# A change to a kernel

A Trainium2 kernel in raw Bass. Each change is traced through the code before it is run; then its result is given, and at the end why.

## The inputs

From the reference program:

~~~python
D_MODEL = 1024
BATCH = 1
SEQ = 1024
DEPTH = 2
DEC_BATCH = 8
DEC_SEQ = 4
PAST_LEN = 8192
PAGE_SIZE = 128
N_MIXERS = 2
BRANCH = D_MODEL
HEAD_DIM = 128
N_HEADS = BRANCH // HEAD_DIM
HEAD_DK = HEAD_DIM
HEAD_DV = HEAD_DIM
CONV_W = 3
HGRN_CHUNK = 64
N_CONV_LAYERS = (DEPTH + 1) // 2
N_HGRN_LAYERS = DEPTH // 2
RMS_EPS = 1e-6
LOG_F_FLOOR = -20.0
kernel_name = "hybrid_shortconv_hgrn2_decode_step"
_drawn_inputs = setup_inputs
def setup_inputs(seed: int = 0) -> dict:
    key = jax.random.key(seed)
    ks = jax.random.split(key, 11)
    E = BRANCH
    return {
        "x_prompt": jax.random.normal(ks[0], (BATCH, SEQ, D_MODEL), jnp.float32),
        "x_sample": jax.random.normal(ks[1], (DEC_BATCH, DEC_SEQ, D_MODEL), jnp.float32),
        "state_conv": jax.random.normal(ks[2], (N_CONV_LAYERS, DEC_BATCH, CONV_W - 1, E), jnp.float32),
        "state_hgrn": 0.5 * jax.random.normal(ks[3], (N_HGRN_LAYERS, DEC_BATCH, N_HEADS, HEAD_DK, HEAD_DV), jnp.float32),
        "norm_pre": 1.0 + 0.05 * jax.random.normal(ks[4], (DEPTH, D_MODEL), jnp.float32),
        "w_in": jax.random.normal(ks[5], (DEPTH, D_MODEL, 4 * E), jnp.float32) * D_MODEL ** -0.5,
        "conv_w": jax.random.normal(ks[6], (N_CONV_LAYERS, CONV_W, E), jnp.float32) * CONV_W ** -0.5,
        "hgrn_lb_logits": 0.5 * jax.random.normal(ks[7], (N_HGRN_LAYERS, E), jnp.float32),
        "hgrn_onorm": 1.0 + 0.05 * jax.random.normal(ks[8], (N_HGRN_LAYERS, HEAD_DV), jnp.float32),
        "w_out": jax.random.normal(ks[9], (DEPTH, E, D_MODEL), jnp.float32) * E ** -0.5,
        "norm_post": 1.0 + 0.05 * jax.random.normal(ks[10], (DEPTH, D_MODEL), jnp.float32),
    }
def setup_inputs(seed=0):
    import zlib
    import numpy as np
    out = dict(_drawn_inputs(seed))
    spreads = {}
    factors = {}
    for name, (base, spread) in spreads.items():
        noise = np.random.default_rng([zlib.crc32(name.encode()), seed]).standard_normal(out[name].shape)
        drawn = base * np.exp(spread * noise) if base else spread * noise
        out[name] = __import__('jax').numpy.asarray(drawn.astype(out[name].dtype))
    for name, factor in factors.items():
        out[name] = (out[name] * factor).astype(out[name].dtype)
    return out
~~~

## The kernel

This version passes the check below. Parts that the changes do not touch are left out, as marked.

~~~python
from contextlib import ExitStack
import concourse.bass as bass
from concourse import mybir
F32 = mybir.dt.float32
F32R = mybir.dt.float32r
U8 = mybir.dt.uint8
ALU = mybir.AluOpType
ACT = mybir.ActivationFunctionType
AX = mybir.AxisListType
P = 128
D = 1024
KT = D // P
NP = 1024
NB, NS = 8, 4
NSAMP = NB * NS
T = NP + NSAMP
CH = T // 3
NCH = 3
CK = NP // P
EPS = 1e-6
F_FLOOR = 2.061153622438558e-09
QSCALE = float(P) ** -0.5
B4 = 4
LEVELS = (4, 8, 16, 32, 64)
MASKED = (4, 8, 16)
TT = CK + 1
HALF = D // 2
ORDER2 = (4, 0, 5, 1, 6, 2, 8, 3, 7)
PARTS = 4
class Events:
    def __init__(self, sem, names):
        self.sem, self.names = sem, list(names)
        self.index = {n: k for k, n in enumerate(self.names)}
        self.cursor = 0
    def now(self, name):
        assert self.names[self.cursor % len(self.names)] == name, (name, self.names[self.cursor % len(self.names)])
        self.cursor += 1
        return self.sem
    def at(self, round_, name):
        return round_ * len(self.names) + self.index[name] + 1
def build(nc, x_prompt, x_sample, state_conv, state_hgrn, norm_pre, w_in, conv_w, lb_logits, onorm,
          w_out, norm_post, y_prompt, y_sample, conv_p, conv_s, hgrn_p, hgrn_s):
    ctx = ExitStack()
    with ctx:
        def sb(name, shape, dt=F32):
            return ctx.enter_context(nc.sbuf_tensor(name, shape, dt))
        def sem(name):
            return ctx.enter_context(nc.semaphore(name))
        REG = 2 * KT * T
        reg_a = sb("reg_a", [P, REG], F32R)
        reg_b = sb("reg_b", [P, REG], F32R)
        wsplit = sb("wsplit", [P, 2, 2, KT, P], F32R)
        wraw = sb("wraw", [P, 2, KT, P])
        def halves(reg):
            return [reg[:, i * KT * T:(i + 1) * KT * T].rearrange("p (k t) -> p k t", k=KT) for i in range(2)]
        def wout_tile(reg, m):
            if m < 2:
                return [wsplit[:, m, i].rearrange("p k c -> p (k c)") for i in range(2)]
            at = 2 * (m - 2) * D
            return [reg[:, at + i * D:at + (i + 1) * D] for i in range(2)]
        ident = sb("ident", [P, P])
        cst = sb("cst", [P, 65])
        PRE, POST, CW, LBL, ONRM = 0, 2 * KT, 4 * KT, 7 * KT, 8 * KT
# ... lines 64 to 69 left out
        ARENA = 11744
# ... lines 71 to 73 left out
            def __init__(self, at=0):
                self.at = at
            def take(self, n):
                self.at += n
                assert self.at <= ARENA, self.at
                return arena[:, self.at - n:self.at]
# ... lines 80 to 93 left out
        UL = 2 + NP
# ... lines 95 to 111 left out
        STK = 3 * NSAMP
# ... lines 113 to 119 left out
        def rows_at(at):
            return arena[:, at:at + D]
        o_x = [rows_at(i * D) for i in range(3)]
        o_n = [rows_at((3 + i) * D) for i in range(2)]
        o_t = rows_at(5 * D + 224 + T)
        o_g = rows_at(8 * T + 64)
        o_tr = [rows_at(8 * T + 64 + (1 + i) * D) for i in range(2)]
        assert 8 * T + 64 + 3 * D <= ARENA
        def o_part(i, half):
            rows = (wraw[:, 0].rearrange("p k c -> p (k c)"), wraw[:, 1].rearrange("p k c -> p (k c)"), r_q, r_vr)[i]
            return rows[:, half * HALF:(half + 1) * HALF]
        bank = [ctx.enter_context(nc.psum_tensor(f"bank{i}", [P, 512], F32)) for i in range(8)]
        x1_dram = nc.dram_tensor("x1_scratch", (T, D), F32, kind="Internal").ap()
# ... lines 133 to 140 left out
        S_AN = Events(sem("start_act_norm"), ["sq", "sd"])
        S_AT = Events(sem("start_act_split"), ["hi"])
        S_DN = Events(sem("start_dve_norm"), ["rs", "xn"])
        S_DT = Events(sem("start_dve_split"), ["ta", "tb"])
        S_LO = Events(sem("start_dve_lo"), ["lo"])
        S_PE = Events(sem("start_pe"), ["ta", "tb"])
        eps_set = sem("eps_set")
        K_PE, K_DVE, K_ACT = sem("const_pe"), sem("const_dve"), sem("const_act")
        C_ACT = Events(sem("conv_act"), ["g0", "g1", "g2", "h0", "h1", "h2"])
        C_DVE = Events(sem("conv_dve"), ["st", "cw", "a0", "a1", "a2", "last", "o0", "o1", "o2", "l0", "l1", "l2"])
        tail_pe, tail_act = sem("state_pe"), sem("state_act")
        y_done, w_used, part_done, part_moved = sem("y_done"), sem("w_out_used"), sem("part_done"), sem("part_moved")
        A_PO = Events(sem("out_act"), ["s0", "s1", "sd1", "sq", "sd2"])
        V_PO = Events(sem("out_dve"), ["ms", "rs", "t0", "t1", "x1", "rs2", "xn"])
        P_TR = Events(sem("turn_pe"), ["ta", "tb"])
        V_TR = Events(sem("turn_dve"), ["ga", "gb", "lo"])
        A_TR = Events(sem("turn_act"), ["hi"])
        A_P2 = Events(sem("out2_act"), ["s0", "s1", "sd1"])
        V_P2 = Events(sem("out2_dve"), ["ms", "rs", "t0", "t1", "x"])
        V_Y = Events(sem("out2_sum"), ["y0", "y1"])
        q_sig, z_sig = sem("q_sig"), sem("z_sig")
        PR = Events(sem("rec_pe"), ["vt", "dg", "L4", "kst", "L8", "os", "L16", "us", "L32", "L64",
                                    "kt", "u", "o0", "o1"])
        VR = Events(sem("rec_dve"), ["lb", "v3", "qc", "k", "fa", "f", "tt", "rf", "rt", "q0", "q2", "q3", "k0", "k2", "k3",
                                     "vl", "vs", "am", "as", "w2", "u2", "qb", "k3c", "kl", "w4", "c4", "u4", "w8", "c8", "u8", "w16", "c16", "u16", "w32", "c32", "u32", "ss",
                                     "sn0", "snew", "w64", "c64", "u64"]
                    + [f"s{c}" for c in range(CK)] + ["r0", "r1", "rs", "rss", "on0", "on1", "ons"])
        AR = Events(sem("rec_act"), ["vh", "vt", "kts", "os", "sqs", "kt", "sq0", "sq1", "sd", "sds"])
# ... lines 169 to 173 left out
        stored = [sem(f"rows_stored{i}") for i in range(3)]
        cout = sem("conv_out")
        NW1, NW2, NW3 = 4 * KT, 5 * KT, 9 * KT
        G_IN2, G_OUT2 = 3 * NW1, 6 * NW1
        def wsrc(w, col):
            return w[:, bass.ds(col, P)].rearrange("(k p) c -> p k c", p=P)
        def emptied(n):
            return n + 1
        def bank_use(n):
            return n - KT
        MID = 6.5
        SPLIT_OUT = {4: (1, 2), 5: (3,), 6: (4,), 7: (5,), 8: (6, 7)}
        def rows_of(i):
            return P if i < CK else NSAMP
        FIRST = ((0, 0), (0, 1), (1, 0), (1, 1), (0, 2), (1, 2), (2, 0), (2, 1), (2, 2))
        block = ctx.enter_context(nc.Block())
        @block.sync
        def _(sp):
            def load_w(n, src, slot, half, guard=True):
                if guard:
                    sp.wait_ge(w_lo, n - 1)
                sp.dma_start(wraw[:, slot], src).then_inc(w_in_s[slot], 16)
            def load_input(i):
                r = rows_of(i)
                src = x_prompt[0, i * P:(i + 1) * P, :] if i < 8 else x_sample.rearrange("b s d -> (b s) d")
                sp.dma_start(st_x[i % 3][0:r, :], src).then_inc(x_in[i % 3], 16)
# ... lines 200 to 204 left out
            for i in range(9):
                if i >= 3:
                    sp.wait_ge(S_DN.sem, S_DN.at(i - 3, "xn"))
                if i:
                    load_input(i)
# ... lines 210 to 218 left out
            def wrows(w, k):
                return w[k * P:(k + 1) * P, :].rearrange("p (k c) -> p k c", k=KT)
            def x_rows(i, out):
                p, s = (y_prompt, y_sample) if out else (x_prompt, x_sample)
                return p[0, i * P:(i + 1) * P, :] if i < CK else s.rearrange("b s d -> (b s) d")
            def load_x(i):
                if i >= 3:
                    sp.wait_ge(V_PO.sem, V_PO.at(i - 3, "xn"))
                    sp.wait_ge(stored[i % 3], 16 * (i // 3))
                sp.dma_start(o_x[i % 3][0:rows_of(i), :], x_rows(i, False)).then_inc(xr_in[i % 3], 16)
            for k in range(KT):
                load_w(NW1 + k, wrows(w_out[0], k), k % 2, None)
# ... lines 231 to 236 left out
            sp.wait_ge(cout, 32)
            sp.dma_start(o_g, norm_post[0:1, :].broadcast_to([P, D])).then_inc(g_in, 16)
            QC, FC, VC, ZC = 0, D, 2 * D, 3 * D
            for i in range(TT):
                if i == 0:
# ... lines 242 to 244 left out
                    load_w(NW2 + 1, wsrc(w_in[1], QC), 1, None)
                sp.wait_ge(V_PO.sem, V_PO.at(i, "x1"))
                sp.dma_start(x1_dram[i * P:i * P + rows_of(i), :], o_x[i % 3][0:rows_of(i), :]).then_inc(stored[i % 3], 16)
                if i + 3 < TT:
                    load_x(i + 3)
# ... lines 250 to 256 left out
            for i in range(3):
                sp.wait_ge(stored[i], 48)
            sp.wait_ge(s0_out, KT * 16)
            sp.wait_ge(sp_out, KT * 16)
            sp.wait_ge(o_lo, KT)
            def load_x1(n):
                i = ORDER2[n]
                if n >= 3:
                    sp.wait_ge(stored[n % 3], 48 + 16 * (n // 3))
                sp.dma_start(o_x[n % 3][0:rows_of(i), :], x1_dram[i * P:i * P + rows_of(i), :]).then_inc(xr_in[n % 3], 16)
            load_x1(0)
            sp.dma_start(o_g, norm_post[1:2, :].broadcast_to([P, D])).then_inc(g_in, 16)
            load_x1(1)
            load_x1(2)
            for n in range(TT):
                i = ORDER2[n]
                sp.wait_ge(V_P2.sem, V_P2.at(n, "x"))
                sp.dma_start(x_rows(i, True), o_x[n % 3][0:rows_of(i), :]).then_inc(stored[n % 3], 16)
                if n + 3 < TT:
                    load_x1(n + 3)
            sp.wait_ge(cout, 32)
            for i in range(3):
                sp.wait_ge(stored[i], 96)
        @block.gpsimd
        def _(pool):
            pool.memset(ident[:, :], 0.0).then_inc(pool_ev.now("id0"), 1)
            pool.wait_ge(pool_ev.sem, pool_ev.at(0, "id0"))
            pool.affine_select(out=ident[:, :], in_=ident[:, :], compare_op=ALU.not_equal, fill=1.0, base=0,
                               pattern=[[-1, P]], channel_multiplier=1).then_inc(pool_ev.now("id"), 1)
            for i, m in enumerate(MASKED):
                scr = st_ms[:, 64 * i:64 * i + 64]
                v = scr.rearrange("p (b r) -> p b r", r=m)
                nb = 64 // m
                pool.memset(scr, 1.0).then_inc(pool_ev.now(f"m{m}a"), 1)
                pool.wait_ge(pool_ev.sem, pool_ev.at(0, f"m{m}a"))
                pool.affine_select(out=v, in_=v, compare_op=ALU.is_ge, fill=0.0, base=0,
                                   pattern=[[-2 * m, nb], [0, m]], channel_multiplier=1).then_inc(pool_ev.now(f"m{m}b"), 1)
                pool.wait_ge(pool_ev.sem, pool_ev.at(0, f"m{m}b"))
                pool.affine_select(out=v, in_=v, compare_op=ALU.is_ge, fill=0.0, base=m - 1,
                                   pattern=[[2 * m, nb], [0, m]], channel_multiplier=-1).then_inc(pool_ev.now(f"m{m}c"), 1)
            for g in range(3):
                own = bmask[g * NSAMP:(g + 1) * NSAMP, :]
                pool.memset(own, 1.0).then_inc(pool_ev.now(f"b{g}a"), 1)
                pool.wait_ge(pool_ev.sem, pool_ev.at(0, f"b{g}a"))
                pool.affine_select(out=own, in_=own, compare_op=ALU.is_ge, fill=0.0, base=0,
                                   pattern=[[-NS, NB]], channel_multiplier=1).then_inc(pool_ev.now(f"b{g}b"), 1)
                pool.wait_ge(pool_ev.sem, pool_ev.at(0, f"b{g}b"))
                pool.affine_select(out=own, in_=own, compare_op=ALU.is_ge, fill=0.0, base=NS - 1,
                                   pattern=[[NS, NB]], channel_multiplier=-1).then_inc(pool_ev.now(f"b{g}c"), 1)
            pool.wait_ge(pool_ev.sem, pool_ev.at(0, "b2c"))
            pool.memset(mask4[:, :], 1.0).then_inc(pool_ev.now("d0"), 1)
            pool.wait_ge(pool_ev.sem, pool_ev.at(0, "d0"))
            v = mask4[:, :].rearrange("p (b r) -> p b r", r=B4)
            pool.affine_select(out=v, in_=v, compare_op=ALU.is_ge, fill=0.0, base=0,
                               pattern=[[-B4, P // B4], [0, B4]], channel_multiplier=1).then_inc(pool_ev.now("d1"), 1)
            pool.wait_ge(pool_ev.sem, pool_ev.at(0, "d1"))
            pool.affine_select(out=v, in_=v, compare_op=ALU.is_ge, fill=0.0, base=0,
                               pattern=[[B4, P // B4], [1, B4]], channel_multiplier=-1).then_inc(pool_ev.now("d2"), 1)
            pool.memset(r_qb[:, :], 0.0).then_inc(pool_ev.now("qb0"), 1)
            def spread_v(h):
                pool.wait_ge(VR.sem, VR.at(h, "vs"))
                pool.tensor_tensor(kv_stk[0:STK, 0:NB * P].rearrange("p (b v) -> p b v", b=NB),
                                   v_stk[0:STK, :].bitcast(F32).unsqueeze(1).broadcast_to([STK, NB, P]),
                                   bmask[0:STK, :].unsqueeze(2).broadcast_to([STK, NB, P]),
                                   ALU.mult).then_inc(pool_rec, 1)
            spread_v(0)
            with pool.Fori(1, KT) as h:
                spread_v(h)
        @block.tensor
        def _(pe):
# ... lines 327 to 338 left out
            def turn_input(i):
                r = rows_of(i)
                pe.wait_ge(S_DN.sem, S_DN.at(i, "xn"))
                if i >= 2:
                    pe.wait_ge(S_DT.sem, S_DT.at(i - 2, "tb"))
                for half in range(2):
                    for k in range(4):
                        kk = half * 4 + k
                        mm = nc.tensor.transpose(bank[pairs[i % 2][half]][:, k * P:k * P + r],
                                                 st_n[i % 2][0:r, kk * P:(kk + 1) * P], ident[0:r, 0:r])
                    mm.then_inc(S_PE.now("ta" if half == 0 else "tb"), 1)
            def group(b, w, src, c, use, mid=None):
                pe.wait_ge(bank_free[b], emptied(use))
                for k in range(KT):
                    if mid and k == KT // 2:
                        mid()
                    rhs = [s[:, k, c * CH:(c + 1) * CH] for s in src]
                    for i, (wi, hi) in enumerate(((0, 0), (1, 0), (0, 1))):
                        mm = nc.tensor.matmul(bank[b][:, 0:CH], w[wi][:, k, :], rhs[hi],
                                              start=(k == 0 and i == 0), stop=(k == KT - 1 and i == 2))
                mm.then_inc(proj_done, 1)
            def slot(i):
                return [wsplit[:, i, 0], wsplit[:, i, 1]]
            h0, o0 = halves(reg_a), halves(reg_b)
            START = {4: (0, 0), 5: (1, 0), 7: (0, 1), 8: (1, 1)}
# ... lines 364 to 373 left out
            def conv_tiles(j, tiles):
                for t in tiles:
                    pe.wait_ge(w_lo, j * 4 + t + 1)
                    for c in range(NCH):
                        group(c, slot(t % 2), h0, c, j * 4 + t)
# ... lines 379 to 382 left out
            for half in range(2):
# ... lines 384 to 387 left out
                mm.then_inc(tail_pe, 1)
            def products(k, halves_, w, src, i, start, stop):
                r = rows_of(i)
                for side, terms in ((0, (0, 1)), (1, (0,))):
                    for b, half in halves_:
                        for wi in terms:
                            mm = nc.tensor.matmul(bank[b][0:r, :], src[side][:, k, i * P:i * P + r],
                                                  w[wi][:, half * HALF:(half + 1) * HALF],
                                                  start=(start and side == 0 and wi == 0), stop=(stop and side == 1))
                return mm
            def turn_rows(i):
                r = rows_of(i)
                pe.wait_ge(V_PO.sem, V_PO.at(i, "xn"))
                if i:
                    pe.wait_ge(V_TR.sem, V_TR.at(i - 1, "gb"))
                for half, name in enumerate(("ta", "tb")):
                    for k in range(4):
                        kk = half * 4 + k
                        mm = nc.tensor.transpose(bank[6 + half][:, k * P:k * P + r],
                                                 o_n[i % 2][0:r, kk * P:(kk + 1) * P], ident[0:r, 0:r])
                    mm.then_inc(P_TR.now(name), 1)
# ... lines 409 to 416 left out
                    for i in range(3):
                        products(k, ((2 * i, 0), (2 * i + 1, 1)), wout_tile(reg_a, k), o0, i, k == 0, False)
            for i in range(3):
                for k in (KT - 2, KT - 1):
                    mm = products(k, ((2 * i, 0), (2 * i + 1, 1)), wout_tile(reg_a, k), o0, i, False, k == KT - 1)
                mm.then_inc(y_done, 1)
            TURN = {(3, 3): 0, (4, 3): 1, (4, 7): 2, (5, 7): 3, (6, 3): 4, (6, 7): 5, (7, 7): 6}
            for i in range(3, TT):
                pe.wait_ge(V_PO.sem, V_PO.at(i - 3, "t1"))
                for k in range(KT):
                    b = 2 * (i % 3)
                    mm = products(k, ((b, 0), (b + 1, 1)), wout_tile(reg_a, k), o0, i, k == 0, k == KT - 1)
                    if k == KT - 1:
                        mm.then_inc(y_done, 1)
                    elif i == TT - 1 and k < 2:
                        mm.then_inc(w_used, 1)
                    if (i, k) in TURN:
                        turn_rows(TURN[i, k])
            h1, o1 = halves(reg_b), halves(reg_a)
            def tokens(c, n=P):
                return slice(c * P, c * P + n)
# ... lines 438 to 450 left out
            def turn_output(h):
                pe.wait_ge(VR.sem, VR.at(h, "ons"))
                for c in range(CK):
                    nc.tensor.transpose(bank[5 + c // 4][:, tokens(c % 4)], r_kt[:, tokens(c)], ident[:, :])
                nc.tensor.transpose(bank[7][:, 256:256 + NSAMP], r_kt[0:NSAMP, CK * P:],
                                    ident[0:NSAMP, 0:NSAMP]).then_inc(ot_done, 1)
            def rec(h, s, last):
# ... lines 458 to 469 left out
                elif s == 3:
# ... lines 471 to 474 left out
                    nc.tensor.matmul(bank[7][0:NSAMP, 0:NSAMP], r_K[:, NP:], r_Q[:, NP:], start=True,
                                     stop=True).then_inc(PR.now("dg"), 1)
                elif s == 4:
                    pe.wait_ge(VR.sem, VR.at(h, "w2"))
# ... lines 479 to 527 left out
            def tile(n, s, use):
                pe.wait_ge(w_lo, n + 1)
                for c in range(NCH):
                    yield lambda c=c, mid=None: group(c, slot(s), h1, c, use, mid)
            for n, (i, c) in enumerate(FIRST):
                pe.wait_ge(w_lo, NW2 + i + 1)
                if i == 0:
                    pe.wait_ge(V_TR.sem, V_TR.at((2, 5, 8)[c], "lo"))
                    pe.wait_ge(V_PO.sem, V_PO.at((6, 6, 7)[c], "t1"))
                group(c, slot(i % 2), h1, c, bank_use(NW2 + i))
                if n < 2:
                    turn_rows(TT - 2 + n)
            def iteration(j, last):
                base = NW2 - 1 + 4 * j
                for t in range(4):
                    runs = list(tile(base + t, (1 + t) % 2, bank_use(base + t)))
                    for c in range(NCH):
                        runs[c](mid=(lambda: rec(j - 1, MID, last)) if 3 * t + c == 7 else None)
                        rec(j - 1, 3 * t + c, last)
            iteration(1, None)
            with pe.Fori(2, KT) as j:
                iteration(j, j - 2)
            def part(n, ks):
                if ks[0] == 0:
                    if n >= NCH:
                        pe.wait_ge(part_moved, n - 2)
                    else:
                        pe.wait_ge(bank_free[n], emptied(bank_use(NW3)))
                for k in ks:
                    mm = products(k, ((n % 3, n % 2),), wout_tile(reg_b, k), o1, n // 2, k == 0, k == KT - 2)
                if ks[-1] == KT - 2:
                    mm.then_inc(part_done, 1)
            def first_parts(*ks):
                for k in ks:
                    pe.wait_ge(w_lo, NW3 + k + 1)
                    if k == 0:
                        pe.wait_ge(o_lo, KT - 1)
                    for n in range(NCH):
                        part(n, (k,))
            others = tuple(range(KT - 1))
            FILL = {4: (0,), 5: (1,), 6: (2, 3), 7: (4,), 8: (5, 6)}
            FILL2 = {9: (3,), 10: (4, 5), 11: (6, 7)}
            runs = list(tile(NW3 - 1, 1, bank_use(NW3 - 1)))
            for s in range(12):
# ... lines 572 to 579 left out
                for n in FILL2.get(s, ()):
                    part(n, others)
            pe.wait_ge(part_moved, 2 * PARTS - 1)
            turn_output(KT - 1)
            pe.wait_ge(part_moved, 2 * PARTS)
            for n, i in enumerate(ORDER2):
                b = 2 * (n % 4)
                where = ((b, 0), (b + 1, 1))
                if n >= 4:
                    pe.wait_ge(V_P2.sem, V_P2.at(n - 4, "t1"))
                elif n == 1:
                    pe.wait_ge(o_rdy, KT)
                if i >= PARTS:
                    for k in range(KT - 1):
                        products(k, where, wout_tile(reg_b, k), o1, i, k == 0, False)
                if n == 0:
                    pe.wait_ge(o_lo, KT)
                    pe.wait_ge(w_lo, NW3 + KT)
                products(KT - 1, where, wout_tile(reg_b, KT - 1), o1, i, i < PARTS, True).then_inc(y_done, 1)
        @block.scalar
        def _(act):
            A = nc.scalar.activation
            def split_hi(s, half, used, dst=None):
                act.wait_ge(w_in_s[s], half * 16)
                act.wait_ge(proj_done, used)
                A(wsplit[:, s, 0] if dst is None else dst, wraw[:, s], ACT.Copy).then_inc(w_hi, 1)
            def normalise(i):
                r = P if i < 8 else NSAMP
                act.wait_ge(x_in[i % 3], 16 * (i // 3 + 1))
                if i:
                    act.wait_ge(S_AN.sem, S_AN.at(i - 1, "sq"))
                A(st_scr[0:r, :], st_x[i % 3][0:r, :], ACT.Square,
                  accum_out=small[0:r, i:i + 1]).then_inc(S_AN.now("sq"), 1)
                act.wait_ge(S_AN.sem, S_AN.at(i, "sq"))
                A(small[0:r, 16 + i:17 + i], small[0:r, i:i + 1], ACT.Sqrt, bias=eps[0:r, :],
                  scale=1.0 / D).then_inc(S_AN.now("sd"), 1)
            def move_v(c):
                act.wait_ge(proj_done, 2 * c + 1)
                A(c_v[:, c * CH:(c + 1) * CH], bank[c][:, 0:CH], ACT.Copy).then_inc(bank_free[c], 1)
# ... lines 619 to 635 left out
            act.wait_ge(S_LO.sem, S_LO.at(8, "lo"))
            def conv_tiles(j, first=False):
                for t in range(1 if first else 0, 4):
                    n3 = 12 * j + 3 * t
# ... lines 640 to 655 left out
            for half in range(2):
                act.wait_ge(tail_pe, 2)
                A(c_last18[0:18, half * 512:(half + 1) * 512], bank[6 + half][0:18, :], ACT.Copy).then_inc(tail_act, 1)
            def square(src, dst, ev, name, col, r):
                A(dst[0:r, :], src, ACT.Square, accum_out=small[0:r, col:col + 1]).then_inc(ev.now(name), 1)
            def col(n, what):
                return 8 * (n % 2) + ("a", "b", "ms", "sd", "rs", "ms2", "sd2", "rs2").index(what)
            def root(n, src, dst, r, scale=1.0 / D):
                return A(small[0:r, col(n, dst):col(n, dst) + 1], small[0:r, col(n, src):col(n, src) + 1], ACT.Sqrt,
                         bias=eps[0:r, :], scale=scale)
            def squares_y(i):
                r = rows_of(i)
                if i >= 2:
                    act.wait_ge(P_TR.sem, P_TR.at(i - 2, "tb"))
                act.wait_ge(y_done, i + 1)
                for half in range(2):
                    square(bank[2 * (i % 3) + half][0:r, :], o_n[i % 2][:, half * HALF:(half + 1) * HALF], A_PO,
                           f"s{half}", col(i, "ab"[half]), r)
            def turned_hi(i):
                r = rows_of(i)
                act.wait_ge(V_TR.sem, V_TR.at(i, "gb"))
                A(halves(reg_b)[0][:, :, i * P:i * P + r], o_tr[i % 2].rearrange("p (k t) -> p k t", k=KT)[:, :, 0:r],
                  ACT.Copy).then_inc(A_TR.now("hi"), 1)
# ... lines 679 to 701 left out
                act.wait_ge(V_PO.sem, V_PO.at(i, "ms"))
# ... lines 703 to 707 left out
                act.wait_ge(V_PO.sem, V_PO.at(i, "x1"))
# ... lines 709 to 718 left out
            def turn_hi(h):
                act.wait_ge(o_rdy, h + 1)
                A(reg_a[:, bass.ds(h * T, T)], r_o, ACT.Copy).then_inc(o_hi, 1)
            states = r_s.rearrange("p (b v) -> p b v", b=NB)
            def rec(h, s, last):
                if s == 1:
                    if last is None:
                        act.wait_ge(V_TR.sem, V_TR.at(TT - 1, "lo"))
                    else:
                        act.wait_ge(sp_out, h * 16)
# ... lines 729 to 754 left out
                elif s == 10:
                    act.wait_ge(PR.sem, PR.at(h, "o1"))
                    for half in range(2):
                        A(r_sq[:, half * 512:(half + 1) * 512], bank[3 + half][:, :], ACT.Square).then_inc(AR.now(f"sq{half}"), 1)
# ... lines 759 to 765 left out
            for n, (i, c) in enumerate(FIRST):
                if n == 6:
                    for k in range(3):
                        act.wait_ge(stored[k], 48)
                    act.wait_ge(V_TR.sem, V_TR.at(TT - 1, "lo"))
                if n:
                    evac("vqf"[i], c, G_IN2 + n + 1, None)
# ... lines 773 to 776 left out
            def iteration(j, last):
                for t, kind in enumerate("qzvf"):
                    for c in range(NCH):
                        if c == 0:
                            split_hi(t % 2, 2 * j + (NW2 + t) // 2 + 1, G_IN2 - 3 + 3 * t + 12 * j)
                        evac(kind, c, G_IN2 - 3 + 3 * t + c + 1 + 12 * j, j - 1)
                        rec(j - 1, 3 * t + c, last)
# ... lines 784 to 786 left out
            def move_parts(first, last):
                for n in range(first, last):
                    act.wait_ge(part_done, n + 1)
                    A(o_part(n // 2, n % 2), bank[n % 3][:, :], ACT.Copy).then_inc(part_moved, 1)
            def split_out(k):
                split_hi(k % 2, (NW3 + k) // 2 + 1, G_OUT2, wout_tile(reg_b, k)[0].rearrange("p (k c) -> p k c", k=KT))
# ... lines 793 to 804 left out
            move_parts(4, 2 * PARTS)
            turn_hi(KT - 1)
            act.wait_ge(o_lo, KT)
            def squares_2(n):
                i = ORDER2[n]
                r = rows_of(i)
                if n >= 2:
                    act.wait_ge(V_P2.sem, V_P2.at(n - 2, "ms"))
                    act.wait_ge(A_P2.sem, A_P2.at(n - 2, "s1"))
                act.wait_ge(y_done, TT + n + 1)
                for half in range(2):
                    if i < PARTS:
                        act.wait_ge(V_Y.sem, V_Y.at(i, f"y{half}"))
                    src = o_part(i, half) if i < PARTS else bank[2 * (n % 4) + half]
                    square(src[0:r, :], o_n[n % 2][:, half * HALF:(half + 1) * HALF], A_P2,
                           f"s{half}", col(n, "ab"[half]), r)
            for n in range(TT):
                r = rows_of(ORDER2[n])
                squares_2(n)
                act.wait_ge(V_P2.sem, V_P2.at(n, "ms"))
                root(n, "ms", "sd", r).then_inc(A_P2.now("sd1"), 1)
        @block.vector
        def _(dve):
            V = nc.vector
            def split_lo(count, s, dst=None, hi=None):
                dve.wait_ge(w_hi, count)
                d, h = (wsplit[:, s, 1], wsplit[:, s, 0]) if dst is None else (dst, hi)
                V.tensor_tensor(d, wraw[:, s], h.bitcast(F32), ALU.subtract).then_inc(w_lo, 1)
# ... lines 833 to 839 left out
            def normalise(i):
                r = P if i < 8 else NSAMP
                dve.wait_ge(S_AN.sem, S_AN.at(i, "sd"))
                V.reciprocal(small[0:r, 32 + i:33 + i], small[0:r, 16 + i:17 + i]).then_inc(S_DN.now("rs"), 1)
                dve.wait_ge(S_DN.sem, S_DN.at(i, "rs"))
                if i >= 2:
                    dve.wait_ge(S_PE.sem, S_PE.at(i - 2, "tb"))
                V.tensor_scalar(st_n[i % 2][0:r, :], st_x[i % 3][0:r, :], small[0:r, 32 + i:33 + i], None,
                                ALU.mult).then_inc(S_DN.now("xn"), 1)
            h_hi, h_lo = halves(reg_a)
            def start_lo(i):
                r = P if i < 8 else NSAMP
                dve.wait_ge(S_AT.sem, S_AT.at(i, "hi"))
                V.tensor_tensor(h_lo[:, :, i * P:i * P + r], st_t[i % 2].rearrange("p (k t) -> p k t", k=KT)[:, :, 0:r],
                                h_hi[:, :, i * P:i * P + r].bitcast(F32), ALU.subtract).then_inc(S_LO.now("lo"), 1)
# ... lines 855 to 878 left out
            dve.wait_ge(K_DVE, 6)
            V.tensor_scalar(lb[:, 1], lb[:, 0], -1.0, 1.0, ALU.mult, ALU.add).then_inc(K_DVE, 1)
            dve.wait_ge(pool_ev.sem, pool_ev.at(0, "qb0"))
            for i, m in enumerate(MASKED):
# ... lines 883 to 885 left out
            accs = c_acc[:, NP:].rearrange("p (b s) -> p b s", b=NB)
            def conv_tiles(j, first=False):
                for t in range(4):
                    n3 = 12 * j + 3 * t
# ... lines 890 to 897 left out
                    if t == 1:
                        for c in range(NCH):
                            dve.wait_ge(proj_done, 2 * c + 2 if first else n3 + (c + 1))
                            dve.wait_ge(bank_free[c], emptied(4 * j + 1))
                            a, b = c * CH, min((c + 1) * CH, NP)
# ... lines 903 to 912 left out
                        for w in (1, 2):
# ... lines 914 to 916 left out
                            V.scalar_tensor_tensor(accs, us[:, :, w:w + NS], c_w[:, w:w + 1], accs, ALU.mult,
                                                   ALU.add).then_inc(C_DVE.now(f"a{w}"), 1)
                        V.tensor_copy(c_last[:, bass.ds(j * 18, 2)], c_u[:, NP:NP + 2])
                        V.tensor_copy(c_last[:, bass.ds(j * 18 + 2, 16)].rearrange("p (b w) -> p b w", b=NB),
# ... lines 921 to 936 left out
                            V.tensor_tensor(reg_b[:, bass.ds(KT * T + c * CH + j * T, CH)], c_o[:, c * CH:(c + 1) * CH],
                                            reg_b[:, bass.ds(j * T + c * CH, CH)].bitcast(F32),
                                            ALU.subtract).then_inc(C_DVE.now(f"l{c}"), 1)
            conv_tiles(0, True)
            with dve.Fori(1, KT) as j:
                conv_tiles(j)
            def col(n, what, r):
                at = 8 * (n % 2) + ("a", "b", "ms", "sd", "rs", "ms2", "sd2", "rs2").index(what)
                return small[0:r, at:at + 1]
            def scaled_y(n, r, V_ev, A_ev, sources, x_ready):
                dve.wait_ge(A_ev.sem, A_ev.at(n, "s1"))
                V.tensor_tensor(col(n, "ms", r), col(n, "a", r), col(n, "b", r), ALU.add).then_inc(V_ev.now("ms"), 1)
                dve.wait_ge(A_ev.sem, A_ev.at(n, "sd1"))
                V.reciprocal(col(n, "rs", r), col(n, "sd", r)).then_inc(V_ev.now("rs"), 1)
                dve.wait_ge(V_ev.sem, V_ev.at(n, "rs"))
                for half in range(2):
                    part = slice(half * HALF, (half + 1) * HALF)
                    V.scalar_tensor_tensor(o_t[0:r, part], sources[half][0:r, :], col(n, "rs", r), o_g[0:r, part],
                                           ALU.mult, ALU.mult).then_inc(V_ev.now(f"t{half}"), 1)
                dve.wait_ge(V_ev.sem, V_ev.at(n, "t1"))
                dve.wait_ge(xr_in[n % 3], x_ready)
                return V.tensor_tensor(o_x[n % 3][0:r, :], o_x[n % 3][0:r, :], o_t[0:r, :], ALU.add)
            def turned(i):
                r = rows_of(i)
                dst = o_tr[i % 2].rearrange("p (k t) -> p k t", k=KT)
                if i >= 2:
                    dve.wait_ge(A_TR.sem, A_TR.at(i - 2, "hi"))
                    dve.wait_ge(V_TR.sem, V_TR.at(i - 2, "lo"))
                for half, (name, g_name) in enumerate((("ta", "ga"), ("tb", "gb"))):
                    dve.wait_ge(P_TR.sem, P_TR.at(i, name))
                    src = bank[6 + half][:, :].rearrange("p (k t) -> p k t", k=4)[:, :, 0:r]
                    first = PRE + KT + 4 * half
                    g = cst[:, first:first + 4].unsqueeze(2).broadcast_to([P, 4, r])
                    V.tensor_tensor(dst[:, 4 * half:4 * half + 4, 0:r], src, g, ALU.mult).then_inc(V_TR.now(g_name), 1)
            def turned_lo(i):
                r = rows_of(i)
                hh, hl = halves(reg_b)
                dve.wait_ge(A_TR.sem, A_TR.at(i, "hi"))
                V.tensor_tensor(hl[:, :, i * P:i * P + r], o_tr[i % 2].rearrange("p (k t) -> p k t", k=KT)[:, :, 0:r],
                                hh[:, :, i * P:i * P + r].bitcast(F32), ALU.subtract).then_inc(V_TR.now("lo"), 1)
            for k in range(1, KT):
                hi, lo = [w.rearrange("p (k c) -> p k c", k=KT) for w in wout_tile(reg_a, k)]
                split_lo(NW1 + k + 1, k % 2, lo, hi)
            dve.wait_ge(g_in, 16)
            for i in range(TT):
                r = rows_of(i)
                if i:
                    dve.wait_ge(V_PO.sem, V_PO.at(i - 1, "x1"))
                scaled_y(i, r, V_PO, A_PO, [bank[2 * (i % 3) + half] for half in range(2)],
                         16 * (i // 3 + 1)).then_inc(V_PO.now("x1"), 1)
                if i == TT - 2:
                    split_lo(NW2 + 1, 0)
                if i:
                    turned(i - 1)
                dve.wait_ge(A_PO.sem, A_PO.at(i, "sd2"))
                V.reciprocal(col(i, "rs2", r), col(i, "sd2", r)).then_inc(V_PO.now("rs2"), 1)
                dve.wait_ge(V_PO.sem, V_PO.at(i, "rs2"))
                V.tensor_scalar(o_n[i % 2][0:r, :], o_x[i % 3][0:r, :], col(i, "rs2", r), None,
                                ALU.mult).then_inc(V_PO.now("xn"), 1)
                if i:
                    turned_lo(i - 1)
# ... lines 998 to 1001 left out
            def pairs(ap, m):
                v = ap.rearrange("p (b two r) -> p b two r", two=2, r=m)
                return v[:, :, 0, :], v[:, :, 1, :]
# ... lines 1005 to 1029 left out
            def every(ap, n, i):
                return ap.rearrange("p (b n) -> p b n", n=n)[:, :, i]
            def prepare(h):
# ... lines 1033 to 1039 left out
                V.tensor_scalar(r_K, r_kr, lbh[:, 1:2], None, ALU.mult).then_inc(VR.now("k"), 1)
                V.tensor_scalar(r_f, r_f, lbh[:, 1:2], lbh[:, 0:1], ALU.mult, ALU.add).then_inc(VR.now("fa"), 1)
                dve.wait_ge(VR.sem, VR.at(h, "fa"))
                V.tensor_scalar(r_f, r_f, F_FLOOR, None, ALU.max).then_inc(VR.now("f"), 1)
                dve.wait_ge(VR.sem, VR.at(h, "f"))
                V.tensor_tensor(r_tt[:, :], every(r_f, 2, 0), every(r_f, 2, 1), ALU.mult).then_inc(VR.now("tt"), 1)
            def gate(h):
                dve.wait_ge(ot_done, h + 1)
                for a, b, src in ((0, 512, bank[5][:, :]), (512, NP, bank[6][:, :]), (NP, T, bank[7][:, 256:256 + NSAMP])):
                    ins = V.scalar_tensor_tensor(r_o[:, a:b], src, cst[:, ONRM:ONRM + 1], r_g[:, a:b], ALU.mult, ALU.mult)
                ins.then_inc(o_rdy, 1)
            def turn_lo(h):
                dve.wait_ge(o_hi, h + 1)
                V.tensor_tensor(reg_a[:, bass.ds(h * T + KT * T, T)], r_o, reg_a[:, bass.ds(h * T, T)].bitcast(F32),
                                ALU.subtract).then_inc(o_lo, 1)
            def rec(h, s, last):
# ... lines 1056 to 1108 left out
                elif s == 7:
# ... lines 1110 to 1116 left out
                    for half, name in enumerate(("sn0", "snew")):
                        V.tensor_tensor(r_s[:, half * 512:(half + 1) * 512], r_s[:, half * 512:(half + 1) * 512],
                                        bank[5 + half][:, :], ALU.add).then_inc(VR.now(name), 1)
                    level(h, 64)
                elif s == 9:
# ... lines 1122 to 1133 left out
                elif s == 10:
                    for half in range(2):
                        dve.wait_ge(AR.sem, AR.at(h, f"sq{half}"))
                        V.tensor_reduce(small[:, 4 * half:4 * half + 4], r_sq[:, half * 512:(half + 1) * 512]
                                        .rearrange("p (c v) -> p c v", c=4), AX.X, ALU.add).then_inc(VR.now(f"r{half}"), 1)
                    dve.wait_ge(AR.sem, AR.at(h, "sd"))
                    V.reciprocal(small[:, 32:32 + CK], small[:, 16:16 + CK]).then_inc(VR.now("rs"), 1)
                    dve.wait_ge(AR.sem, AR.at(h, "sds"))
                    V.reciprocal(small[0:NSAMP, 32 + CK:33 + CK], small[0:NSAMP, 16 + CK:17 + CK]).then_inc(VR.now("rss"), 1)
# ... lines 1143 to 1150 left out
            def evac(kind, c, j):
                sig, buf = (q_sig, r_q) if kind == "q" else (z_sig, r_g)
                cols = slice(c * CH, (c + 1) * CH)
                dve.wait_ge(sig, 3 * j + (c + 1))
                V.scalar_tensor_tensor(buf[:, cols], buf[:, cols], QSCALE if kind == "q" else 1.0, bank[c][:, 0:CH],
                                       ALU.mult, ALU.mult).then_inc(bank_free[c], 1)
# ... lines 1157 to 1161 left out
            for k in range(3):
                dve.wait_ge(stored[k], 48)
            def iteration(j, last):
                prepare(j - 1)
                for t, kind in enumerate("qzvf"):
                    for c in range(NCH):
                        if kind == "q":
                            evac("q", c, j)
                        elif kind == "z":
                            evac("z", c, j - 1)
                        rec(j - 1, 3 * t + c, last)
                        if c == 0:
                            split_lo(4 * j + (NW2 + t + 1), t % 2)
# ... lines 1175 to 1185 left out
                    split_lo(NW3 + k + 1, k % 2, lo, hi)
            gate(KT - 1)
            turn_lo(KT - 1)
            dve.wait_ge(g_in, 32)
            for n, i in enumerate(ORDER2):
                r = rows_of(i)
                if n:
                    dve.wait_ge(V_P2.sem, V_P2.at(n - 1, "x"))
                sources = [bank[2 * (n % 4) + half] for half in range(2)]
                if i < PARTS:
                    dve.wait_ge(y_done, TT + n + 1)
                    dve.wait_ge(part_moved, 2 * i + 2)
                    for half in range(2):
                        V.tensor_tensor(o_part(i, half), o_part(i, half), sources[half][:, :],
                                        ALU.add).then_inc(V_Y.now(f"y{half}"), 1)
                    sources = [o_part(i, half) for half in range(2)]
                scaled_y(n, r, V_P2, A_P2, sources, 48 + 16 * (n // 3 + 1)).then_inc(V_P2.now("x"), 1)
_INS = ["x_prompt", "x_sample", "state_conv", "state_hgrn", "norm_pre", "w_in", "conv_w", "hgrn_lb_logits",
        "hgrn_onorm", "w_out", "norm_post"]
_OUTS = [(1, NP, D), (NB, NS, D), (1, 1, 2, D), (1, NB, 2, D), (1, 1, KT, P, P), (1, NB, KT, P, P)]
def kernel(**inputs):
    import numpy as _np
    import concourse.bacc as _bacc
    from concourse.bass_utils import run_bass_kernel_spmd as _run
    nc = _bacc.Bacc("TRN2", target_bir_lowering=False, num_devices=1)
    arrays, args = {}, []
    for name in _INS:
        a = _np.ascontiguousarray(inputs[name])
        arrays[f"in_{name}"] = a
        args.append(nc.dram_tensor(f"in_{name}", a.shape, F32, kind="ExternalInput").ap())
    for i, shape in enumerate(_OUTS):
        args.append(nc.dram_tensor(f"out_{i}", shape, F32, kind="ExternalOutput").ap())
# ... lines 1218 to 1221 left out
~~~

## The check

Each version is built for the chip and then run in the instruction-level simulator with its race detector on. The run must end, and the outputs must be finite and agree with the reference within bounds. A version can fail by a data race, a semaphore race, a deadlock, NaN or inf, wrong values, a read of memory that it has not written, or a refusal by the build. The simulator fills memory that was never written with NaN and refuses most reads of bytes that still belong to an earlier tile.

## Change 1, to the kernel above

~~~diff
--- before.py
+++ after.py
@@ -151,12 +151,13 @@
         tail_pe, tail_act = sem("state_pe"), sem("state_act")
         y_done, w_used, part_done, part_moved = sem("y_done"), sem("w_out_used"), sem("part_done"), sem("part_moved")
         A_PO = Events(sem("out_act"), ["s0", "s1", "sd1", "sq", "sd2"])
-        V_PO = Events(sem("out_dve"), ["ms", "rs", "t0", "t1", "x1", "rs2", "xn"])
+        V_PO = Events(sem("out_dve"), ["t0", "t1", "ms", "rs", "x1", "rs2", "xn"])
         P_TR = Events(sem("turn_pe"), ["ta", "tb"])
         V_TR = Events(sem("turn_dve"), ["ga", "gb", "lo"])
         A_TR = Events(sem("turn_act"), ["hi"])
         A_P2 = Events(sem("out2_act"), ["s0", "s1", "sd1"])
-        V_P2 = Events(sem("out2_dve"), ["ms", "rs", "t0", "t1", "x"])
+        V_P2 = Events(sem("out2_dve"), ["t0", "t1", "ms", "rs", "x"])
+        first_half_x = sem("first_half_x")
         V_Y = Events(sem("out2_sum"), ["y0", "y1"])
         q_sig, z_sig = sem("q_sig"), sem("z_sig")
         PR = Events(sem("rec_pe"), ["vt", "dg", "L4", "kst", "L8", "os", "L16", "us", "L32", "L64",
@@ -270,13 +271,19 @@
             load_x1(2)
             for n in range(TT):
                 i = ORDER2[n]
+                if n == TT - 1:
+                    sp.wait_ge(first_half_x, 1)
+                    sp.dma_start(x_rows(i, True)[:, 0:HALF], o_x[n % 3][0:rows_of(i), 0:HALF]).then_inc(stored[n % 3], 16)
+                    sp.wait_ge(V_P2.sem, V_P2.at(n, "x"))
+                    sp.dma_start(x_rows(i, True)[:, HALF:], o_x[n % 3][0:rows_of(i), HALF:]).then_inc(stored[n % 3], 16)
+                    continue
                 sp.wait_ge(V_P2.sem, V_P2.at(n, "x"))
                 sp.dma_start(x_rows(i, True), o_x[n % 3][0:rows_of(i), :]).then_inc(stored[n % 3], 16)
                 if n + 3 < TT:
                     load_x1(n + 3)
             sp.wait_ge(cout, 32)
             for i in range(3):
-                sp.wait_ge(stored[i], 96)
+                sp.wait_ge(stored[i], 96 + 16 * (i == (TT - 1) % 3))
         @block.gpsimd
         def _(pool):
             pool.memset(ident[:, :], 0.0).then_inc(pool_ev.now("id0"), 1)
@@ -423,6 +430,7 @@
             TURN = {(3, 3): 0, (4, 3): 1, (4, 7): 2, (5, 7): 3, (6, 3): 4, (6, 7): 5, (7, 7): 6}
             for i in range(3, TT):
                 pe.wait_ge(V_PO.sem, V_PO.at(i - 3, "t1"))
+                pe.wait_ge(A_PO.sem, A_PO.at(i - 3, "s1"))
                 for k in range(KT):
                     b = 2 * (i % 3)
                     mm = products(k, ((b, 0), (b + 1, 1)), wout_tile(reg_a, k), o0, i, k == 0, k == KT - 1)
@@ -534,6 +542,7 @@
                 if i == 0:
                     pe.wait_ge(V_TR.sem, V_TR.at((2, 5, 8)[c], "lo"))
                     pe.wait_ge(V_PO.sem, V_PO.at((6, 6, 7)[c], "t1"))
+                    pe.wait_ge(A_PO.sem, A_PO.at((6, 6, 7)[c], "s1"))
                 group(c, slot(i % 2), h1, c, bank_use(NW2 + i))
                 if n < 2:
                     turn_rows(TT - 2 + n)
@@ -587,8 +596,16 @@
                 where = ((b, 0), (b + 1, 1))
                 if n >= 4:
                     pe.wait_ge(V_P2.sem, V_P2.at(n - 4, "t1"))
+                    if ORDER2[n - 4] >= PARTS:
+                        pe.wait_ge(A_P2.sem, A_P2.at(n - 4, "s1"))
                 elif n == 1:
                     pe.wait_ge(o_rdy, KT)
+                if n == TT - 1:
+                    for half in range(2):
+                        for k in range(KT):
+                            mm = products(k, where[half:half + 1], wout_tile(reg_b, k), o1, i, k == 0, k == KT - 1)
+                        mm.then_inc(y_done, 1)
+                    continue
                 if i >= PARTS:
                     for k in range(KT - 1):
                         products(k, where, wout_tile(reg_b, k), o1, i, k == 0, False)
@@ -811,8 +828,8 @@
                 if n >= 2:
                     act.wait_ge(V_P2.sem, V_P2.at(n - 2, "ms"))
                     act.wait_ge(A_P2.sem, A_P2.at(n - 2, "s1"))
-                act.wait_ge(y_done, TT + n + 1)
                 for half in range(2):
+                    act.wait_ge(y_done, TT + n + 1 + (half if n == TT - 1 else 0))
                     if i < PARTS:
                         act.wait_ge(V_Y.sem, V_Y.at(i, f"y{half}"))
                     src = o_part(i, half) if i < PARTS else bank[2 * (n % 4) + half]
@@ -943,19 +960,24 @@
             def col(n, what, r):
                 at = 8 * (n % 2) + ("a", "b", "ms", "sd", "rs", "ms2", "sd2", "rs2").index(what)
                 return small[0:r, at:at + 1]
-            def scaled_y(n, r, V_ev, A_ev, sources, x_ready):
+            def scaled_y(n, r, V_ev, A_ev, sources, x_ready, ready, split=False):
+                for half in range(2):
+                    ready(half)
+                    part = slice(half * HALF, (half + 1) * HALF)
+                    V.tensor_tensor(o_t[0:r, part], sources[half][0:r, :], o_g[0:r, part],
+                                    ALU.mult).then_inc(V_ev.now(f"t{half}"), 1)
                 dve.wait_ge(A_ev.sem, A_ev.at(n, "s1"))
                 V.tensor_tensor(col(n, "ms", r), col(n, "a", r), col(n, "b", r), ALU.add).then_inc(V_ev.now("ms"), 1)
                 dve.wait_ge(A_ev.sem, A_ev.at(n, "sd1"))
                 V.reciprocal(col(n, "rs", r), col(n, "sd", r)).then_inc(V_ev.now("rs"), 1)
                 dve.wait_ge(V_ev.sem, V_ev.at(n, "rs"))
-                for half in range(2):
-                    part = slice(half * HALF, (half + 1) * HALF)
-                    V.scalar_tensor_tensor(o_t[0:r, part], sources[half][0:r, :], col(n, "rs", r), o_g[0:r, part],
-                                           ALU.mult, ALU.mult).then_inc(V_ev.now(f"t{half}"), 1)
-                dve.wait_ge(V_ev.sem, V_ev.at(n, "t1"))
                 dve.wait_ge(xr_in[n % 3], x_ready)
-                return V.tensor_tensor(o_x[n % 3][0:r, :], o_x[n % 3][0:r, :], o_t[0:r, :], ALU.add)
+                if split:
+                    V.scalar_tensor_tensor(o_x[n % 3][0:r, 0:HALF], o_t[0:r, 0:HALF], col(n, "rs", r), o_x[n % 3][0:r, 0:HALF],
+                                           ALU.mult, ALU.add).then_inc(first_half_x, 1)
+                part = slice(HALF if split else 0, D)
+                return V.scalar_tensor_tensor(o_x[n % 3][0:r, part], o_t[0:r, part], col(n, "rs", r), o_x[n % 3][0:r, part],
+                                              ALU.mult, ALU.add)
             def turned(i):
                 r = rows_of(i)
                 dst = o_tr[i % 2].rearrange("p (k t) -> p k t", k=KT)
@@ -983,7 +1005,7 @@
                 if i:
                     dve.wait_ge(V_PO.sem, V_PO.at(i - 1, "x1"))
                 scaled_y(i, r, V_PO, A_PO, [bank[2 * (i % 3) + half] for half in range(2)],
-                         16 * (i // 3 + 1)).then_inc(V_PO.now("x1"), 1)
+                         16 * (i // 3 + 1), lambda half: dve.wait_ge(y_done, i + 1)).then_inc(V_PO.now("x1"), 1)
                 if i == TT - 2:
                     split_lo(NW2 + 1, 0)
                 if i:
@@ -1192,6 +1214,7 @@
                 if n:
                     dve.wait_ge(V_P2.sem, V_P2.at(n - 1, "x"))
                 sources = [bank[2 * (n % 4) + half] for half in range(2)]
+                ready = lambda half: dve.wait_ge(y_done, TT + n + 1 + (half if n == TT - 1 else 0))
                 if i < PARTS:
                     dve.wait_ge(y_done, TT + n + 1)
                     dve.wait_ge(part_moved, 2 * i + 2)
@@ -1199,7 +1222,8 @@
                         V.tensor_tensor(o_part(i, half), o_part(i, half), sources[half][:, :],
                                         ALU.add).then_inc(V_Y.now(f"y{half}"), 1)
                     sources = [o_part(i, half) for half in range(2)]
-                scaled_y(n, r, V_P2, A_P2, sources, 48 + 16 * (n // 3 + 1)).then_inc(V_P2.now("x"), 1)
+                    ready = lambda half: dve.wait_ge(V_Y.sem, V_Y.at(i, f"y{half}"))
+                scaled_y(n, r, V_P2, A_P2, sources, 48 + 16 * (n // 3 + 1), ready, n == TT - 1).then_inc(V_P2.now("x"), 1)
 _INS = ["x_prompt", "x_sample", "state_conv", "state_hgrn", "norm_pre", "w_in", "conv_w", "hgrn_lb_logits",
         "hgrn_onorm", "w_out", "norm_post"]
 _OUTS = [(1, NP, D), (NB, NS, D), (1, 1, 2, D), (1, NB, 2, D), (1, 1, KT, P, P), (1, NB, KT, P, P)]
~~~

### Trace

1. Hunks in order.
 - `V_PO` and `V_P2` are renamed in order: `t0, t1, ms, rs` replaces `ms, rs, t0, t1`. A semaphore `first_half_x` is added.
 - Sync: the last output tile (n=8) is stored as two column halves, and the final wait on `stored[2]` rises to 112.
 - Tensor, three places: a wait on ACT's `s1` beside the `t1` waits, guarding banks 0 to 5 in the first layer and, in the second, only the banks of tiles with `ORDER2[n - 4] >= PARTS`. For n=8 the two halves are computed one after the other, with two increments of `y_done`.
 - Scalar: the `y_done` wait moves inside the half loop.
 - Vector: `scaled_y` multiplies the source by `o_g` first, then takes the root's reciprocal, then does one fused multiply-add into `o_x`. It gains `ready` and `split`.
 - Callers pass `ready` lambdas.

2. Does the event order match the asserts? `scaled_y` issues `t0`, `t1`, `ms`, `rs`; the caller then gives `x1` or `x`, and the first layer adds `rs2`, `xn`. That is exactly both new lists. `V_P2.at(n, "rs")` is 5n+4 and `at(n, "x")` is 5n+5; for n=8 these are 44 and 45. `first_half_x` is outside the list and is incremented once. The assert closes.

3. The removed `dve.wait_ge(V_ev.sem, V_ev.at(n, "t1"))` ordered the write of `o_t` before its read. Is the new read of `o_t` ordered? The fused op follows `dve.wait_ge(V_ev.sem, V_ev.at(n, "rs"))`. At n=0 that is value 4, which needs t0, t1, ms and rs all finished. Both `o_t` halves and `col(n, "rs")` are therefore complete. The Trainium skill's Vector page warns that a same-engine read after write needs a semaphore; this one has it.

4. Write after read on `o_t`: the caller waits for `x1` of i-1 or `x` of n-1 before entering, so the last reader is done. At i=0 the old code wrote `o_t` after `s1`; now it is after `y_done` 1 and `g_in` 16. The `g_in` load follows `sp.wait_ge(cout, 32)`. At the second layer's n=0 the guards are `g_in` 32, issued after the waits on `s0_out`, `sp_out` and `o_lo` KT, and `y_done` 10, which PE gives only after `pe.wait_ge(o_lo, KT)`. The old order through ACT's `act.wait_ge(o_lo, KT)` is thus still supplied.

5. Counts of `y_done`. The first layer gives 3+6 = 9. The second gives one for n=0..7, reaching 17, then two for n=8: 18 and 19. ACT at n=8 waits 9+8+1+half = 18, then 19. DVE's `ready` waits the same. `ORDER2[8]` is 7, at least PARTS, so the part path is not taken and r is 128. The lambdas are called in the iteration that makes them, so n and i hold the right values.

6. PE at n=8: `where[half:half+1]` is `((0, 0),)` and then `((1, 1),)`, so banks 0 and 1. `start` is true for k=0, side 0, first term, once per bank; `stop` comes at k=7, side 1. All eight k are included, so the `continue` skips no products. `o_lo` KT and `w_lo` NW3+KT were waited for at n=0. While half 1 is accumulated into bank 1, ACT and DVE read bank 0: different banks.

7. Reuse of banks by PE. `t1` no longer implies `s1`, since DVE may finish before ACT squares. First layer: i=3 writes banks 0 and 1 after both `t1(0)` and `s1(0)`; i=8 writes 4 and 5 after both events of 5. `FIRST`: c=0 and 1 wait on 6 (banks 0, 1), c=2 on 7 (banks 2, 3). Second layer: n=4 waits for n=0 (i=4, with s1), n=5 for n=1 (i=0). For i=0 the bank is read only by the `V_Y` add, and ACT squares `o_part`; `t1(1)` follows DVE's own `V_Y` wait. n=6 waits for 5 with s1, n=7 for i=1, n=8 for i=6 with s1. Closed.

8. Can the s1 waits deadlock? PE at i=3 waits `s1(0)`, which needs `y_done` 1, already given. At i=5, `s1(2)` needs `P_TR.at(0, "tb")`, and `turn_rows(0)` ran at (3,3). At i=8, `s1(5)` needs `tb(3)`, issued at (5,7). At `FIRST`, `s1(6)` needs `tb(4)` at (6,3), and `s1(7)` needs `tb(5)` at (6,7). All come earlier in PE's stream. The old `t1` already depended on `s1`, so no new edge appears. DVE's `ms` waits for `s1`, which does not wait for `t0` or `t1` of the same tile.

9. Scalars in `small`: ACT overwrites a and b of parity n after `ms(n-2)`, which is still after their read. `sd` at n is written after `ms(n)`; DVE issues that only after `x(n-1)`, so `rs(n-2)` has read the old value. The first layer's `P_TR(i-2, "tb")` follows `xn(i-2)`, a still later event.

10. The split store. `first_half_x` reaches 1 when columns 0..511 of `o_x[2]` are done. The DMA reads those columns while DVE writes 512..1023: disjoint bytes. The second store waits `x`, value 45. `stored[2]` gets 48 in the first layer, then n=2 to 64, n=5 to 80, n=8 by two DMAs to 112. The load for n=8 waited for 80, before either split store. The only wait with both in flight is for 112, the full total, so the DMA page's warning about a partial sum of two in-flight DMAs does not apply. `stored[0]` and `stored[1]` end at 96.

11. Operands and arithmetic: `V.tensor_tensor(o_t, bank, o_g, mult)` has one PSUM input and one SBUF input, which the PSUM page allows, all float32 from partition 0. `scalar_tensor_tensor(o_x, o_t, rs, o_x, mult, add)` gives (y·g)·rs + x, the old value with a changed rounding order. For i<PARTS the source is `o_part`, with `V_Y` waited for per half before its read; ACT waits the same events.

12. Simultaneous readers: after `y_done` 1, ACT squares bank 0 and DVE multiplies bank 0, with nothing between them; the removed order was the `s1` wait ahead of the DVE read. The pair recurs at every first-layer tile and at second-layer tiles with i at least PARTS. Is this a fault? Both accesses are reads, so no value depends on their order. The PSUM page, however, states that on silicon a ScalarE read and a VectorE read of one bank and quadrant collide, with an error and wrong data. On the chip this is a real hazard. Whether the simulator's detector counts two reads as a conflict is not stated by the Trainium skill; a detector of data races needs a write in the pair, and every write of these banks is ordered by steps 6 and 7.

13. Hidden lines: ACT's first-layer loop body around `ms` and `x1` is partly left out, and nothing is assumed of it beyond its printed waits. No printed wait names an event that the reorder removes.

14. Weighing: counts, bank reuse, the split store and the reordered arithmetic all close. The riskiest new access is DVE's early read of the product banks, closed against PE by `ready` and by PE's `t1` wait; `pe.wait_ge(A_PO.sem, A_PO.at(i - 3, "s1"))` beside it closes ACT's read. Against ACT it is read beside read, the one remaining risk, which would appear as a bank conflict if the simulator counts it. The forecast is a pass, with that reservation.

Verdict before the run: it passes the check (chance of passing: 64 in 100).

### Result

The version failed with a data race.

~~~text
PsumBankConflict: PSUM bank conflict (core 0): Activation READ(bank0) and the earlier DVE READ(bank0) both use PSUM bank 0, partitions 0-31, and nothing orders them: the earlier instruction is DVE instruction #322 and engine Activation is only synchronized with DVE instructions through #321.
Prior Instruction I-4658 : DVE TensorTensor wait:S[y_done]>=1 out=[dt.float32@arena_set+6400:[[11744, 128], [1, 512]]] in=[dt.float32@bank0_set:[[512, 128], [1, 512]], dt.float32@arena_set+8512:[[11744, 128], [1, 512]]] op=AluOpType.mult  update:S[out_dve]++1
Current Instruction I-3746 : ACT Activation wait:S[y_done]>=1 out=[dt.float32@arena_set+3072:[[11744, 128], [1, 512]], dt.float32@small_set:[[48, 128], [1, 1]]] in=[dt.float32@bank0_set:[[512, 128], [1, 512]], 0, 1, 0] func=ActivationFunctionType.Square  update:S[out_act]++1
~~~

## Trying a fix

Step 12 found this: the ACT `Square` and DVE #322 both read bank 0 after `y_done` 1. Synchronization stops at #321. Tying `ready(half)` to ACT's `s{half}` orders each pair in both layers, keeping the multiply ahead of the root; the `o_part` path needs no change.

~~~diff
--- before.py
+++ after.py
@@ -1006,5 +1006,6 @@
                     dve.wait_ge(V_PO.sem, V_PO.at(i - 1, "x1"))
                 scaled_y(i, r, V_PO, A_PO, [bank[2 * (i % 3) + half] for half in range(2)],
-                         16 * (i // 3 + 1), lambda half: dve.wait_ge(y_done, i + 1)).then_inc(V_PO.now("x1"), 1)
+                         16 * (i // 3 + 1),
+                         lambda half: dve.wait_ge(A_PO.sem, A_PO.at(i, f"s{half}"))).then_inc(V_PO.now("x1"), 1)
                 if i == TT - 2:
                     split_lo(NW2 + 1, 0)
@@ -1215,5 +1216,5 @@
                     dve.wait_ge(V_P2.sem, V_P2.at(n - 1, "x"))
                 sources = [bank[2 * (n % 4) + half] for half in range(2)]
-                ready = lambda half: dve.wait_ge(y_done, TT + n + 1 + (half if n == TT - 1 else 0))
+                ready = lambda half: dve.wait_ge(A_P2.sem, A_P2.at(n, f"s{half}"))
                 if i < PARTS:
                     dve.wait_ge(y_done, TT + n + 1)
~~~

Each DVE bank read now follows ACT's square of that half, which itself follows `y_done`, including 18 and 19 for the last tile. `t1` implies `s1` again on these paths, so left-out waits on `t1` keep their old meaning. No count changes, and ACT's squares need no product of their own tile, so no wait cycle appears. The remaining risk is a second fault in the split store or left-out lines; a pass is likely. Chance of passing: 88 in 100.

The patched version passed the check.

The run confirms the order within both layers' bank pairs, but not on a chip, where the patched version was not run. The patch cures the fault and gives up overlap of a half's two reads. "Each DVE bank read now follows ACT's square" is false of the `V_Y` adds. "Need no product" holds of DVE's multiply, which is what rules out a cycle, but not of PE's `products`, which `y_done` signals. The forecast's left-out `t1` waits are a guess. PE's added `s1` waits are now redundant.

## Why change 1 failed

By the run's message, two engines may not use one PSUM bank and partition range unordered, reads included. In the passing kernel, `dve.wait_ge(A_ev.sem, A_ev.at(n, "s1"))` stood before the bank reads in `scaled_y`; the change moved it behind them.

On a chip, the Trainium skill's PSUM page has ScalarE and VectorE reads colliding on one bank and quadrant, with an error and mostly wrong data.

The trace in hindsight. Step 12 found the exact pair and then dismissed it: "a detector of data races needs a write in the pair". That definition was assumed. The printed check does not define a data race so narrowly, and the PSUM page cited in the same step counts reads against reads as collisions. That page was the reason to forecast a failure before the run.

Step 14 carried the error on, calling the access closed against PE and the rest a reservation. Step 2 matched the event order without asking what the moved `s1` wait had protected. Step 4 noticed that the write of `o_t` now follows `y_done` 1 and `g_in` 16 instead of `s1`, and looked only at `o_t`.

The counts in steps 2, 5 and 10 hold: `x` of n=8 is 45, `y_done` ends at 19, `stored[2]` ends at 112. The same unordered pair stood in the second layer for tiles with i at least PARTS, which the failing run's message does not show; the second lambda of the patched version orders it there.

To carry over. When a wait moves behind a PSUM read so that two engines start on one signal, check each pair on the same bank and quadrant, two reads included. The order must come from waits that lead from one engine's completion to the other's start, directly or through a third engine; a producer count that both wait for does not order them.
